# A change to a kernel

A Trainium2 kernel in raw Bass. Each change is traced through the code before it is run; then its result is given, and at the end why.

## The inputs

From the reference program:

~~~python
D_MODEL = 1024
BATCH = 1
SEQ = 256
DEPTH = 2
ATTN_HEADS = 8
HEAD_DIM = 64
ATTN_WIDTH = ATTN_HEADS * HEAD_DIM
CONV_GROUPS = 8
CONV_WIDTH = D_MODEL - ATTN_WIDTH
CONV_KERNEL = 31
MIX_IN = 3 * ATTN_WIDTH + 2 * CONV_WIDTH
ROPE_THETA = 10000.0
MOBA_BLOCK = 256
MOBA_TOPK = 3
MOBA_Q_CHUNK = 32
PEER_HEADS = 8
PEER_NKEYS = 128
PEER_EXPERTS = PEER_NKEYS * PEER_NKEYS
PEER_QDIM = 256
PEER_HALF = PEER_QDIM // 2
PEER_TOPK = 16
PEER_TOK_CHUNK = 128
DEEPNORM_ALPHA = (2 * DEPTH) ** 0.25
DEEPNORM_BETA = (8 * DEPTH) ** -0.25
LN_EPS = 1e-5
kernel_name = "hymba_moba_conformer_peer_deepnorm"
_drawn_inputs = setup_inputs
def setup_inputs(seed: int = 0) -> dict:
    key = jax.random.key(seed)
    ks = jax.random.split(key, 16)
    f32 = jnp.float32
    x = jax.random.normal(ks[0], (BATCH, SEQ, D_MODEL), f32)
    col_scale = jnp.concatenate([
        jnp.ones((2 * ATTN_WIDTH,), f32),
        jnp.full((ATTN_WIDTH,), DEEPNORM_BETA, f32),
        jnp.ones((2 * CONV_WIDTH,), f32)])
    w_in = jax.random.normal(ks[1], (DEPTH, D_MODEL, MIX_IN), f32) * D_MODEL ** -0.5 * col_scale
    conv_w = jax.random.normal(ks[2], (DEPTH, CONV_KERNEL, CONV_WIDTH), f32) * CONV_KERNEL ** -0.5
    conv_b = 0.01 * jax.random.normal(ks[3], (DEPTH, CONV_WIDTH), f32)
    conv_ln_g = 1.0 + 0.01 * jax.random.normal(ks[4], (DEPTH, CONV_WIDTH), f32)
    conv_ln_b = 0.01 * jax.random.normal(ks[5], (DEPTH, CONV_WIDTH), f32)
    w_out = jax.random.normal(ks[6], (DEPTH, D_MODEL, D_MODEL), f32) * D_MODEL ** -0.5 * DEEPNORM_BETA
    ln1_g = 1.0 + 0.01 * jax.random.normal(ks[7], (DEPTH, D_MODEL), f32)
    ln1_b = 0.01 * jax.random.normal(ks[8], (DEPTH, D_MODEL), f32)
    peer_wq = jax.random.normal(ks[9], (DEPTH, D_MODEL, PEER_HEADS * PEER_QDIM), f32) * D_MODEL ** -0.5
    peer_keys = jax.random.normal(ks[10], (DEPTH, PEER_HEADS, 2, PEER_NKEYS, PEER_HALF), f32) * PEER_HALF ** -0.5
    peer_u = jax.random.normal(ks[11], (DEPTH, PEER_EXPERTS, D_MODEL), f32) * D_MODEL ** -0.5
    peer_v = jax.random.normal(ks[12], (DEPTH, PEER_EXPERTS, D_MODEL), f32) * DEEPNORM_BETA
    ln2_g = 1.0 + 0.01 * jax.random.normal(ks[13], (DEPTH, D_MODEL), f32)
    ln2_b = 0.01 * jax.random.normal(ks[14], (DEPTH, D_MODEL), f32)
    return {"x": x, "w_in": w_in, "conv_w": conv_w, "conv_b": conv_b,
            "conv_ln_g": conv_ln_g, "conv_ln_b": conv_ln_b, "w_out": w_out,
            "ln1_g": ln1_g, "ln1_b": ln1_b, "peer_wq": peer_wq, "peer_keys": peer_keys,
            "peer_u": peer_u, "peer_v": peer_v, "ln2_g": ln2_g, "ln2_b": ln2_b}
def setup_inputs(seed=0):
    import zlib
    import numpy as np
    out = dict(_drawn_inputs(seed))
    spreads = {}
    factors = {'conv_b': 2.841, 'conv_ln_g': 3.419, 'conv_ln_b': 3.476}
    for name, (base, spread) in spreads.items():
        noise = np.random.default_rng([zlib.crc32(name.encode()), seed]).standard_normal(out[name].shape)
        drawn = base * np.exp(spread * noise) if base else spread * noise
        out[name] = __import__('jax').numpy.asarray(drawn.astype(out[name].dtype))
    for name, factor in factors.items():
        out[name] = (out[name] * factor).astype(out[name].dtype)
    return out
~~~

## The kernel

This version passes the check below. Parts that the changes do not touch are left out, as marked.

~~~python
from contextlib import ExitStack
import numpy as np
import concourse.bass as bass
from concourse import mybir
P = 128
SEQ, D, DEPTH = 256, 1024, 2
HEADS, DH = 8, 64
AW = HEADS * DH
CW = D - AW
TAPS = 31
PH, NK, TOPK = 8, 128, 16
HC = 2 * PH
ALPHA = (2 * DEPTH) ** 0.25
EPS = 1e-5
SCALE = DH ** -0.5
MASKED = -1e30
LOWEST = -3e38
TT = SEQ // P
KC = D // P
CT = CW // P
PAIRS = HEADS // 2
HALF = D // 2
AG0 = 0
QKV0 = AG0 + 2 * CT
WO0 = QKV0 + 3 * (KC // 2)
WQ0 = WO0 + KC
U0 = WQ0 + HC
V0 = U0 + NK
TILES = V0 + NK
RING = 4
HI_LEAD, LO_LEAD = 3, 2
WHI_LEAD, WLO_LEAD = 2, 1
GROUP = 8
GROUPS = SEQ // GROUP
GROUP_TILES = NK // 2 // GROUPS
TURN_GROUPS = RING // GROUP_TILES
SHIFTS, SHIFTED = 4, 3
STRIP = P // SHIFTS
WINDOW = 288
TAP_STEPS = (2, 8, 8)
assert SHIFTS * TAP_STEPS[-1] == TAPS + 1
PE_SHARE = SHIFTS * TAP_STEPS[0]
REACH = [SHIFTS * (steps - 1) + SEQ for steps in TAP_STEPS]
assert max(REACH) + SHIFTS - 1 <= WINDOW
PER_CHUNK = TAPS + 3
DVE_TAPS = ((0, 0, 4, 3, 4, 4, 4, 3), (4, 6, 4, 6, 2, 0, 6, 4))
assert sum(map(sum, DVE_TAPS)) == 2 * TAPS - PE_SHARE
PROBS_RING = 4
TURNS = NK // RING
LAST = TURNS - 1
TOP_GROUPS = 4
AT_START, AT_NORM = (20, 4), (0, 44)
KEEP_X = 5
SCORE_GROUPS = HC // TOP_GROUPS
PAIR_HEADS = 2
WIDE_TURN, EXP_TURN, CHOSEN_TURN = 7, 8, 14
ADD_LAG, GELU_LAG = RING, RING - 1
G_TURN = TURNS // 2
A_RESTS = ((1, 0, 1, 0),) * 6 + ((1, 1, 1, 0),) * 2
B_RESTS = (0, 1, 1, 0)
C_RESTS = (1, 1, 1)
PARTS = 3
SEG = NK // 2
WIDE, NARROW = 4, 4
WIDE_SUMS = WIDE * TOPK
SUMS = WIDE_SUMS + (TOPK - WIDE) * NARROW
assert (WIDE + 1) * (NARROW + 1) > TOPK
DVE_STEPS = 465
class Signal:
    def __init__(self, ctx, nc, name, per_layer, unit=1, primed=0):
        self.sem = ctx.enter_context(nc.semaphore(name))
        self.per_layer, self.unit, self.primed = per_layer, unit, primed
        self.one = (self.sem, unit)
    def __call__(self, layer, k):
        return self.sem, (layer * self.per_layer + k + self.primed) * self.unit
class Steps:
    def __init__(self, engine, sem, base, per_turn):
        self.engine, self.sem, self.per_turn = engine, sem, per_turn
        self.base, self.n = base, 0
    def __call__(self, instruction):
        instruction.then_inc(self.sem, 1)
        self.n += 1
        return self.n
    def settle(self, n=None):
        self.engine.wait_ge(self.sem, self.base + (self.n if n is None else n))
    def settle_alone(self, held):
        self.settle()
        self.engine.sem_inc(held, 1)
    def turn(self, i, per_turn):
        return Steps(self.engine, self.sem, self.base + self.n + i * per_turn, per_turn)
    def ended(self, turn, turns=1):
        assert turn.n == turn.per_turn, (turn.n, turn.per_turn)
        self.n += turns * turn.n
def build(nc, x_in, stream, keys_t, conv_p, ln_p, rope, causal, x1_dram, out):
    f32, f32r, u32, bf16 = (mybir.dt.float32, mybir.dt.float32r, mybir.dt.uint32,
                            mybir.dt.bfloat16)
    ALU, ACT = mybir.AluOpType, mybir.ActivationFunctionType
    X = mybir.AxisListType.X
    ds = bass.ds
    ctx = ExitStack()
    with ctx:
        start = (nc.sbuf_base + 31) // 32 * 32
        used = [start]
        def place(name, shape, dt=f32, at=None):
            size = int(np.prod(shape[1:])) * (2 if dt == bf16 else 4)
            if at is None:
                at = used[0]
                used[0] += size
            return nc.alloc_sbuf_tensor_at(name, shape, dt, offset=at)
        raw = place("raw", [P, RING, D])
        hi = place("hi", [P, RING, D], f32r)
        lo = place("lo", [P, RING, D], f32r)
        x_at = used[0]
        x = place("x", [P, TT, D])
        gated_a = place("gated_a", [P, PARTS, GROUP, SEG], bf16, at=x_at)
        one_hot = place("onehots", [P, GROUP, 3 * SEG], bf16, at=x_at + 3072)
        i_t = place("i_t", [P, SEQ, 3, 2], bf16, at=x_at + 6144)
        gate_rest = place("gate_rest", [P, PARTS - 1, P], at=x_at)
        used[0] = x_at + 6144 + SEQ * 3 * 2 * 2
        ident = place("ident", [P, P])
        iota = place("iota", [P, P])
        key_block = place("key_blocks", [P, 5, SEG], bf16)
        gate_part = place("gate_part", [P, GROUPS, PARTS, GROUP, 2], bf16)
        xt_at = used[0]
        xt = place("xt", [P, KC, 2, SEQ], f32r)
        ws = place("w_split", [P, RING, 2, SEQ], f32r, at=xt_at)
        ones = place("ones", [P, P])
        ident_b, tri = place("ident_b", [P, P], bf16), place("causal", [P, P], bf16)
        small = place("small", [P, 160])
        act = used[0]
        h = place("h", [P, NK * SEQ])
        assert used[0] <= nc.sbuf_top, used[0]
        h_blocks = h[:, :].rearrange("p (b t) -> p b t", t=SEQ)
        def inside(name, at, shape, dt=f32):
            assert at + int(np.prod(shape[1:])) * 4 <= NK * SEQ * 4
            return place(name, shape, dt, at=act + at)
        ln2_g, ln2_b = inside("ln2_g", 0, [P, D]), inside("ln2_b", 4096, [P, D])
        ln1_g, ln1_b = inside("ln1_g", 8192, [P, D]), inside("ln1_b", 12288, [P, D])
        rope_sb = inside("rope_sb", 16384, [P, TT, 2, DH])
        conv_sb = inside("conv_sb", 18944, [P, CT, TAPS + 3])
        u_pad = inside("u_pad", 19968, [P, CT, WINDOW])
        acc = inside("conv_acc", 24576, [P, CT, SEQ])
        xc = inside("conv_centred", 28672, [P, CT, SEQ])
        sq = inside("conv_squares", 32768, [P, CT, SEQ])
        sg = inside("sigmoid", 36864, [P, CT, SEQ])
        rstd = inside("conv_rstd", 40960, [P, 2, SEQ])
        q_sb = inside("q_rotated", 43008, [P, TT, AW])
        k_sb = inside("k_rotated", 47104, [P, TT, AW])
        m1, m2 = inside("rope_cos_part", 51200, [P, AW]), inside("rope_sin_part", 53248, [P, AW])
        v_sb = inside("v", 55296, [P, TT, AW])
        q_t = inside("q_t", 59392, [P, PAIRS, SEQ])
        k_t = inside("k_t", 63488, [P, PAIRS, SEQ])
        four_taps = inside("four_taps_of_strips", 68608, [P, SHIFTS, SHIFTED * PER_CHUNK - SHIFTS])
        tri_f = inside("causal_f", 67584, [P, P])
        pr = inside("probs", 73728, [P, PROBS_RING, 3 * P])
        p_t = inside("probs_t", 79872, [P, PROBS_RING, 3 * P])
        shifted = [inside(f"shifted_u{n}", at, [P, SHIFTS, WINDOW])
                   for n, at in enumerate((73728, 86016, 90624))]
        spread = [inside(f"spread_taps{n}", at, [P, SHIFTS, TAP_STEPS[n], STRIP])
                  for n, at in enumerate((79872, 95232, 99328))]
        mixed = inside("mixed", 104448, [P, KC, 2, SEQ], f32r)
        res = inside("residual", 120832, [P, TT, D])
        ln_spare = inside("ln_squares_unused", 86016, [P, D])
        qp_t = inside("peer_q_t", 19968, [P, HC, SEQ])
        keys_sb = inside("keys_sb", 67584, [P, HC, NK])
        s_at = (NK * 3 // 4) * SEQ * 4
        s_sb = inside("scores", s_at, [P, TT * HC * NK])
        t0 = s_at + TT * HC * NK * 4
        top_iu = inside("top_index_u", t0 + 2048, [P, TT, HC, TOPK], u32)
        sg_rest = inside("topk_rest", t0 + 4096, [P, TT, TOP_GROUPS, NK])
        top_v = inside("top_values", t0 + 9216, [P, TT, HC, TOPK])
        top_i = inside("top_index", t0 + 11264, [P, TT, HC, TOPK])
        best_v = inside("best_values", t0 + 13312, [P, TT, PH, TOPK])
        best_c = inside("best_places", t0 + 14336, [P, TT, PH, TOPK], u32)
        gate = inside("gates", t0 + 15360, [P, TT, PH, TOPK])
        comb = inside("pair_sums", t0, [P, PAIR_HEADS * TT, SUMS])
        comb_rest = inside("pair_sums_rest", t0 + 4096, [P, PAIR_HEADS * TT, SUMS])
        cmp = inside("place_matches", t0, [P, 2, TT, TOPK, TOPK])
        hit = inside("matched_keys", t0 + 4096, [P, 2, TT, TOPK, TOPK])
        def late(name, n, dt=f32):
            return inside(name, s_at + 1024 * n, [P, TT, PH, TOPK], dt)
        e1, e2, row_u, col_u = late("first_keys", 0), late("second_keys", 1), late("row_place", 2, u32), late("column_place", 3, u32)
        row_f, col_f, narrow_u, narrow_f = late("row_place_f", 4), late("column_place_f", 5), late("narrow_place", 6, u32), late("narrow_place_f", 7)
        is_narrow, place_f = late("is_narrow", 8), late("place_f", 9)
        gate_sum = inside("gate_sums", s_at + 10752, [P, TT, PH])
        gate_inv = inside("gate_inverses", s_at + 10816, [P, TT, PH])
        cut = [0]
        def piece(n):
            cut[0] += n
            assert cut[0] <= 160
            return small[:, cut[0] - n:cut[0]]
        row_max, neg_max, row_sum, row_inv = piece(16), piece(16), piece(16), piece(16)
        ln_sum, ln_mean, ln_squares = piece(2 * TT), piece(TT), piece(TT)
        ln_std, ln_rstd, eps = piece(TT), piece(TT), piece(1)
        strip_sum, strip_part = piece(STRIP), piece(STRIP)
        bank = [ctx.enter_context(nc.psum_tensor(f"bank{n}", [P, 512], f32)) for n in range(8)]
        acc_banks = bank[0:4]
        ring_banks = bank[4:8]
        ag_banks = [bank[2 * c:2 * c + 2] for c in range(CT)]
        conv_banks = {1: bank[5], 2: bank[7], 3: bank[6]}
        mean_bank, var_bank, pt_bank, pv_bank = bank[0], bank[1], bank[4], bank[5]
        score_banks = bank[6:8]
        def signal(name, per_layer, unit=1, primed=0):
            return Signal(ctx, nc, name, per_layer, unit, primed)
        raw_in = [signal(f"raw_in{j}", TILES // RING, 16) for j in range(RING)]
        hi_done = signal("hi_done", TILES)
        lo_done = [signal(f"lo_done{j}", TILES // RING) for j in range(RING)]
        tile_used = signal("tile_used", TILES, primed=RING)
        x_loaded = [signal(f"x_loaded{t}", 1, 16) for t in range(TT)]
        consts_made = signal("consts_made", 1)
        pool_setup = signal("pool_setup", 1)
        x_ready = signal("x_ready", 2 * TT, primed=2 * TT)
        xt_used = signal("first_chunks_used", 1)
        first_summed = signal("first_tokens_summed", 2)
        half_summed = signal("second_tokens_half_summed", 2)
        rope_in, ln1_in = signal("rope_in", 1, 16), signal("ln1_params_in", 2, 16)
        conv_in = signal("conv_params_in", 1, 16)
        keys_in = signal("keys_in", 1, 16)
        ln2_in = signal("ln2_params_in", 2, 16)
        xt_ps, xt_hi, xt_lo = signal("xt_ps", 8), signal("xt_hi", 8), signal("xt_lo", 8)
        sig_done, conv_u = signal("sigmoid_done", CT), signal("conv_u", CT)
        rotated, v_done = signal("rotated", 2 * TT), signal("v_done", TT)
        qk_ps, qk_done = signal("qk_t_ps", 4), signal("qk_t_done", 4)
        sc_ps = signal("scores_ps", HEADS)
        masks_made, eps_made = signal("masks_made", 2), signal("eps_made", 1)
        max_done, exp_done = signal("max_done", HEADS), signal("exp_done", 2 * HEADS)
        pr_done, pt_ps = signal("probs_done", HEADS), signal("probs_t_ps", HEADS)
        pt_done, pv_ps = signal("probs_t_done", HEADS), signal("pv_ps", PAIRS)
        mix_hi, mix_lo = signal("mixed_hi", PAIRS), signal("mixed_lo", PAIRS)
        mix_conv_hi, mix_conv = signal("mixed_conv_hi", CT), signal("mixed_conv", CT)
        acc_done, mean_ps = signal("conv_done", 1), signal("conv_mean_ps", 1)
        centred, sq_done = signal("conv_centred_done", 1), signal("conv_squares_done", 1)
        var_ps, var_done = signal("conv_var_ps", 1), signal("conv_var_done", 1)
        std_done, normed = signal("conv_std_done", 1), signal("conv_normed", CT)
        silu_done = signal("silu_done", CT)
        ln_meaned, ln_squared = signal("ln_mean", 2 * TT), signal("ln_squares", 2 * TT)
        ln_root = signal("ln_root", 2 * TT)
        x1_ready = signal("x1_ready", 2 * TT)
        x1_kept, x1_back = signal("x1_in_dram", TT, 16), signal("x1_back", TT, 16)
        u_kept = signal("u_in_dram", SHIFTED, 16)
        shifted_in = signal("shifted_u_in", SHIFTED * SHIFTS, 16)
        four_taps_in = signal("four_taps_in", SHIFTS, 16)
        strips_summed = signal("strip_sums", SHIFTS - 1)
        spread_made, conv_ps = signal("spread_taps_made", SHIFTED), signal("conv_ps", SHIFTED)
        conv_out = signal("conv_ps_out", 2)
        qp_done, sp_ps = signal("peer_q_done", HC), signal("peer_scores_ps", TT * 4)
        s_done = signal("peer_scores_done", TT * 4)
        best_done, gate_exp = signal("best_done", 1), signal("gate_exp", 1)
        chosen, chosen_ps = signal("chosen", 1), signal("chosen_t_ps", TT)
        tables = signal("chosen_tables", TT)
        n_wide = NK - RING * WIDE_TURN
        u_half, u_added = signal("u_half_kept", n_wide), signal("u_added", n_wide)
        gelu_done = signal("gelu_done", NK, primed=RING)
        hot_done, gated_done = signal("onehots_done", 2 * GROUPS), signal("gated_done", 2 * GROUPS)
        blocks_made = signal("key_blocks_made", 5)
        g_ps, w_done = signal("gate_matrix_ps", 2 * GROUPS), signal("w_done", 2 * GROUPS, primed=2)
        whi_done, wlo_done = signal("w_hi_done", NK), signal("w_lo_done", NK)
        out_done = signal("out_done", 1, 16)
        act_held = ctx.enter_context(nc.semaphore("act_held"))
        pe_held = ctx.enter_context(nc.semaphore("pe_held"))
        dve_held = ctx.enter_context(nc.semaphore("dve_held"))
        pool_held = ctx.enter_context(nc.semaphore("pool_held"))
        dve_steps = ctx.enter_context(nc.semaphore("dve_steps"))
        block = ctx.enter_context(nc.Block())
        @block.sync
        def _(sp):
            def load(turn, rows, j):
                sp.wait_ge(*lo_done[j](0, turn))
                sp.dma_start(raw[:, j, :], stream[ds((RING * rows + j) * P, P), :])\
                  .then_inc(*raw_in[j].one)
            sp.dma_start(raw[:, 0, :], stream[0:P, :]).then_inc(*raw_in[0].one)
            for t in range(TT):
                sp.dma_start(x[:, t, :], x_in[t * P:(t + 1) * P, :]).then_inc(*x_loaded[t].one)
            for j in range(1, RING):
                sp.dma_start(raw[:, j, :], stream[j * P:(j + 1) * P, :]).then_inc(*raw_in[j].one)
            turns = TILES // RING
# ... lines 277 to 307 left out
        def _(pool):
# ... lines 309 to 319 left out
            def diagonal(s):
                return ident[:, s * STRIP:(s + 1) * STRIP]
# ... lines 322 to 330 left out
            for layer in range(DEPTH):
                def w_rest(i, j):
                    pool.wait_ge(*whi_done(layer, RING * i + (j + 1)))
                    nc.gpsimd.tensor_tensor(
                        ws[:, j, 1, :], h[:, ds(i * (RING * SEQ) + j * SEQ, SEQ)],
                        ws[:, j, 0, :].bitcast(f32), ALU.subtract).then_inc(*wlo_done.one)
                with pool.Fori(0, TURNS) as i:
                    for j in range(RING):
                        w_rest(i, j)
        @block.scalar
        def _(act):
# ... lines 342 to 344 left out
            for layer in range(DEPTH):
                def head(turn, j):
                    turn, j = turn + j // RING, j % RING
                    act.wait_ge(*raw_in[j](layer, turn + 1))
                    act.wait_ge(*tile_used(layer, RING * turn + (j - RING + 1)))
                    nc.scalar.activation(hi[:, j, :], raw[:, j, :], ACT.Copy).then_inc(*hi_done.one)
                def x_heads(done):
                    for c in range(4):
                        act.wait_ge(*xt_ps(layer, done + c + 1))
                        nc.scalar.activation(
                            xt[:, 2 * c:2 * c + 2, 0, :],
                            ring_banks[c][:, :].rearrange("p (k t) -> p k t", k=2), ACT.Copy)\
                          .then_inc(*xt_hi.one)
                def root(which, t):
                    act.wait_ge(*ln_meaned(layer, TT * which + t + 1))
                    nc.scalar.activation(ln_spare[:, :], res[:, t, :], ACT.Square,
                                         bias=ln_mean[:, t:t + 1],
                                         accum_out=ln_squares[:, t:t + 1])\
                      .then_inc(*ln_squared.one)
                    act.wait_ge(*ln_squared(layer, TT * which + t + 1))
                    nc.scalar.activation(ln_std[:, t:t + 1], ln_squares[:, t:t + 1], ACT.Sqrt,
                                         scale=1.0 / D, bias=eps[:, :]).then_inc(*ln_root.one)
# ... lines 367 to 373 left out
                def qk_transposed(c):
                    act.wait_ge(*qk_ps(layer, c + 1))
                    nc.scalar.activation((q_t, k_t)[c // 2][:, 2 * (c % 2):2 * (c % 2) + 2, :],
                                         acc_banks[c][:, :]
                                         .rearrange("p (k t) -> p k t", k=2),
                                         ACT.Copy).then_inc(*qk_done.one)
                def kept_columns(n, s=0, width=WINDOW):
                    return x1_dram[0:P, n * WINDOW + s:n * WINDOW + s + width]
                def keep_u(n):
                    act.wait_ge(*conv_u(layer, CT - SHIFTED + n + 1))
                    act.dma_start(kept_columns(n), u_pad[:, CT - SHIFTED + n, :])\
                       .then_inc(*u_kept.one)
                def load_shifted(n):
                    act.wait_ge(*u_kept(layer, n + 1))
                    for s in range(SHIFTS):
                        act.dma_start(shifted[n][s * STRIP:(s + 1) * STRIP, :, 0:REACH[n]],
                                      kept_columns(n, s, REACH[n])
                                      .rearrange("(b c) t -> c b t", c=STRIP))\
                           .then_inc(*shifted_in.one)
# ... lines 393 to 406 left out
                def conv_from_ps(c):
                    act.wait_ge(*conv_ps(layer, c))
                    nc.scalar.activation(acc[:, c, :], conv_banks[c][:, 0:SEQ], ACT.Identity,
                                         scale=1.0, bias=conv_sb[:, c, TAPS:TAPS + 1])\
                      .then_inc(*conv_out.one)
# ... lines 412 to 429 left out
                def probs_transposed(g):
                    act.wait_ge(*pt_ps(layer, g + 1))
                    nc.scalar.activation(p_t[:, g % PROBS_RING, :], pt_bank[:, 0:3 * P], ACT.Copy)\
                      .then_inc(*pt_done.one)
                def pv_heads(pair):
                    act.wait_ge(*pv_ps(layer, pair + 1))
                    nc.scalar.activation(mixed[:, pair, 0, :], pv_bank[:, 0:SEQ], ACT.Copy)\
                      .then_inc(*mix_hi.one)
                def exps(g):
                    act.wait_ge(*max_done(layer, g + 1))
                    slot = g % PROBS_RING
                    for t, (c0, c1) in enumerate(((0, P), (P, 3 * P))):
                        nc.scalar.activation(pr[:, slot, c0:c1], score_banks[g % 2][:, c0:c1],
                                             ACT.Exp, scale=SCALE,
                                             bias=neg_max[:, 2 * g + t:2 * g + t + 1],
                                             accum_out=row_sum[:, 2 * g + t:2 * g + t + 1])\
                          .then_inc(*exp_done.one)
# ... lines 447 to 475 left out
                for g in range(HEADS):
# ... lines 477 to 479 left out
                    if g < 2:
                        head(0, WO0 + 2 + g)
                    if g >= 2 and g % 2 == 0:
                        pv_heads(g // 2 - 1)
                        head(0, WO0 + PAIRS + g // 2 - 1)
# ... lines 485 to 494 left out
                def score_group(c):
                    for t in range(TT):
                        act.wait_ge(*sp_ps(layer, TT * c + t + 1))
                        at = (t * HC + c * TOP_GROUPS) * NK
                        nc.scalar.activation(s_sb[:, at:at + TOP_GROUPS * NK],
                                             ring_banks[(TT * c + t) % 4][:, :], ACT.Copy)\
                          .then_inc(*s_done.one)
                for n in range(WQ0, U0):
# ... lines 503 to 506 left out
                    if n == WQ0 + KEEP_X:
                        act.wait_ge(*x1_ready(layer, 2 * TT))
                        for t in range(TT):
                            act.dma_start(x1_dram[t * P:(t + 1) * P, :], x[:, t, :])\
                               .then_inc(*x1_kept.one)
                    if n > WQ0 and (n - WQ0) % TOP_GROUPS == 0:
                        score_group((n - WQ0) // TOP_GROUPS - 1)
                nc.scalar.preload_act_table(ACT.Gelu)
                def u_block(i, j):
                    return h[:, ds(i * (RING * SEQ) + j * SEQ, SEQ)]
                def late_gelu(i, j):
                    act.wait_ge(*u_added(layer, RING * (i - WIDE_TURN) + (j + 1)))
                    act.sem_inc(act_held, 1)
                    nc.scalar.activation(u_block(i, j), u_block(i, j), ACT.Gelu)\
                      .then_inc(*gelu_done.one)
                def u_turn(i, wide=True, first=False, before_last=None, after_first=None):
                    for j in range(RING):
                        head(i + U0 // RING, j + HI_LEAD)
                        if after_first and j == 1:
                            after_first()
                        if before_last and j == RING - 1:
                            before_last()
                        act.wait_ge(*tile_used(layer, RING * i + (U0 + j + 1)))
# ... lines 530 to 537 left out
                def last_gelus(i):
                    for j in range(RING - GELU_LAG, RING):
                        late_gelu(i, j)
# ... lines 541 to 557 left out
                def w_head(i, j):
                    i, j = i + j // RING, j % RING
                    act.wait_ge(*tile_used(layer, RING * i + (V0 + j - RING + 1)))
                    nc.scalar.activation(ws[:, j, 0, :], h[:, ds(i * (RING * SEQ) + j * SEQ, SEQ)],
                                         ACT.Copy).then_inc(*whi_done.one)
                def first_w_heads():
                    act.wait_ge(*w_done(layer, GROUPS))
                    act.wait_ge(*xt_used(layer, 1))
                    for b in range(WHI_LEAD):
                        nc.scalar.activation(ws[:, b, 0, :], h[:, b * SEQ:(b + 1) * SEQ],
                                             ACT.Copy).then_inc(*whi_done.one)
                u_turn(LAST, before_last=first_w_heads)
                last_gelus(LAST)
                def v_turn(i):
                    for j in range(RING):
                        head(i + V0 // RING, j + HI_LEAD)
                        w_head(i, j + WHI_LEAD)
                with act.Fori(0, G_TURN - 1) as i:
                    v_turn(i)
                for j in range(RING):
                    head(G_TURN - 1 + V0 // RING, j + HI_LEAD)
                    if j + WHI_LEAD == RING:
                        act.wait_ge(*w_done(layer, 2 * GROUPS))
                    w_head(G_TURN - 1, j + WHI_LEAD)
                act.wait_ge(*x1_kept(layer, TT))
                for t in range(TT):
# ... lines 584 to 591 left out
                for j in range(RING):
                    if j + HI_LEAD < RING:
                        head(LAST + V0 // RING, j + HI_LEAD)
                    if j + WHI_LEAD < RING:
                        w_head(LAST, j + WHI_LEAD)
                nc.scalar.preload_act_table(ACT.Sqrt)
                root(1, 0)
# ... lines 599 to 603 left out
        def _(dve):
# ... lines 605 to 619 left out
            for layer in range(DEPTH):
                step = Steps(dve, dve_steps, layer * DVE_STEPS, DVE_STEPS)
                def rest(turn, j):
                    turn, j = turn + j // RING, j % RING
                    dve.wait_ge(*hi_done(layer, RING * turn + (j + 1)))
                    vec.tensor_tensor(lo[:, j, :], raw[:, j, :], hi[:, j, :].bitcast(f32),
                                      ALU.subtract).then_inc(*lo_done[j].one)
                def add_halves(i, j):
                    dve.wait_ge(*u_half(layer, RING * (i - WIDE_TURN) + (j + 1)))
                    here = h[:, ds(i * (RING * SEQ) + j * SEQ, SEQ)]
                    vec.tensor_tensor(here, ring_banks[j][:, 0:SEQ], here, ALU.add)\
                       .then_inc(*u_added.one)
                def x_rests(done):
                    for c in range(4):
                        dve.wait_ge(*xt_hi(layer, done + c + 1))
                        vec.tensor_tensor(xt[:, 2 * c:2 * c + 2, 1, :],
                                          ring_banks[c][:, :].rearrange("p (k t) -> p k t", k=2),
                                          xt[:, 2 * c:2 * c + 2, 0, :].bitcast(f32),
                                          ALU.subtract).then_inc(*xt_lo.one)
                def layer_norm(which, gain, shift, last):
                    halves = [slice(c * HALF, (c + 1) * HALF) for c in range(2)]
                    def summed(t, c):
                        cols = halves[c]
                        step(vec.scalar_tensor_tensor(
                            res[:, t, cols], x[:, t, cols], ALPHA, acc_banks[2 * t + c][:, :],
                            ALU.mult, ALU.add,
                            accum_out=ln_sum[:, 2 * t + c:2 * t + c + 1]))
# ... lines 647 to 656 left out
                    def scaled_shift(t):
                        dve.wait_ge(*ln_root(layer, TT * which + t + 1))
                        step(vec.reciprocal(ln_rstd[:, t:t + 1], ln_std[:, t:t + 1]))
                        step.settle()
                        for cols in halves:
                            vec.scalar_tensor_tensor(
                                x[:, t, cols], x[:, t, cols], ln_rstd[:, t:t + 1],
                                shift[:, cols], ALU.mult, ALU.add).then_inc(*last.one)
# ... lines 665 to 762 left out
                def row_maxima(g):
                    dve.wait_ge(*sc_ps(layer, g + 1))
                    for t, (c0, c1) in enumerate(((0, P), (P, 3 * P))):
                        step(vec.reduce_max(row_max[:, 2 * g + t:2 * g + t + 1],
                                            score_banks[g % 2][:, c0:c1], X))
                    step.settle()
                    vec.tensor_scalar(neg_max[:, 2 * g:2 * g + 2], row_max[:, 2 * g:2 * g + 2],
                                      -SCALE, None, ALU.mult).then_inc(*max_done.one)
# ... lines 771 to 780 left out
                def pv_rests(pair):
                    dve.wait_ge(*mix_hi(layer, pair + 1))
                    vec.tensor_tensor(mixed[:, pair, 1, :], pv_bank[:, 0:SEQ],
                                      mixed[:, pair, 0, :].bitcast(f32), ALU.subtract)\
                       .then_inc(*mix_lo.one)
                def conv_rest(c):
                    dve.wait_ge(*mix_conv_hi(layer, c + 1))
                    vec.tensor_tensor(mixed[:, PAIRS + c, 1, :], sq[:, c, :],
                                      mixed[:, PAIRS + c, 0, :].bitcast(f32), ALU.subtract)\
                       .then_inc(*mix_conv.one)
# ... lines 791 to 816 left out
                for g in range(HEADS):
                    if g + 1 < HEADS:
                        normalise(g + 1)
                    if g + 2 < HEADS:
                        row_maxima(g + 2)
                    if g >= 2 and g % 2 == 0:
                        pv_rests(g // 2 - 1)
                    if g < 3:
# ... lines 825 to 834 left out
                def more_rests(count):
                    for n in range(made[0], made[0] + count):
                        rest(0, n)
                        if n - ADD_LAG >= U0 + RING * WIDE_TURN:
                            add_halves((n - ADD_LAG - U0) // RING, n % RING)
                    made[0] += count
# ... lines 841 to 894 left out
                def whole(t):
                    return t[:, :, :, :]
# ... lines 897 to 929 left out
                for e in range(PH):
                    for half, place in enumerate((row_f, col_f)):
                        step(vec.tensor_tensor(
                            cmp[:, half], place[:, :, e, :][:, :, :, None].to_broadcast(
                                [P, TT, TOPK, TOPK]), number, ALU.is_equal))
                    more_rests(C_RESTS[0])
# ... lines 936 to 993 left out
                def u_rest(i, j, alone=False):
                    rest(i + U0 // RING, j + LO_LEAD)
                    if not alone:
                        add_halves(i + (j + LO_LEAD) // RING - ADD_LAG // RING,
                                   (j + LO_LEAD) % RING)
                def u_rests(i):
                    for j in range(RING):
                        u_rest(i, j)
# ... lines 1002 to 1023 left out
                def gate_block(seg, i, k):
                    dve.wait_ge(*g_ps(layer, seg * GROUPS + TURN_GROUPS * i + (k + 1)))
                    here = h_blocks[:, seg * SEG:(seg + 1) * SEG,
                                    ds(i * (TURN_GROUPS * GROUP) + k * GROUP, GROUP)]
                    src = (acc_banks, ring_banks)[seg][k % 2][:, :]
                    vec.tensor_tensor(here, src.rearrange("p (t b) -> p b t", b=SEG), here,
                                      ALU.mult).then_inc(*w_done.one)
                def gate_turn(seg, i, following, first=False):
                    for k in range(TURN_GROUPS):
# ... lines 1033 to 1036 left out
                        for j in range(GROUP_TILES):
                            if seg == 0:
                                u_rest(i + G_TURN, GROUP_TILES * k + j, first and k == 0)
                            else:
                                rest(i + V0 // RING, GROUP_TILES * k + j + LO_LEAD)
                            if after and j == 0:
                                gated(*after)
                one_hots(0, 0, 0)
# ... lines 1045 to 1070 left out
        def _(pe):
# ... lines 1072 to 1076 left out
            for layer in range(DEPTH):
                def keep_clock(count, t):
                    for n in range(count):
                        c, k = n % 4, n // 4 % 2
                        mm(ring_banks[c][:, k * SEQ + t * P:k * SEQ + (t + 1) * P],
                           ident_b[:, :], tri[:, :], start=True, stop=True)
# ... lines 1083 to 1094 left out
                def weight(part, slot, k):
                    return (hi, lo)[part][:, slot, k * P:(k + 1) * P]
                def tile_by_x(slot, dst):
                    for k in range(KC):
                        mm(dst, weight(0, slot, k), xt[:, k, 0, :], start=k == 0, stop=False)
                        mm(dst, weight(0, slot, k), xt[:, k, 1, :], start=False, stop=False)
                        last = mm(dst, weight(1, slot, k), xt[:, k, 0, :], start=False,
                                  stop=k == KC - 1)
                    last.then_inc(*tile_used.one)
                def first_by_x(n0, dsts, before):
                    for n, dst in enumerate(dsts, n0):
                        pe.wait_ge(*hi_done(layer, n + 1))
                        for k in range(KC):
                            if n == n0 and k % 2 == 0:
                                pe.wait_ge(*xt_hi(layer, before + k // 2 + 1))
                            mm(dst, weight(0, n % RING, k), xt[:, k, 0, :], start=k == 0,
                               stop=False)
                    for n, dst in enumerate(dsts, n0):
                        for k in range(KC):
                            if n == n0 and k % 2 == 0:
                                pe.wait_ge(*xt_lo(layer, before + k // 2 + 1))
                            mm(dst, weight(0, n % RING, k), xt[:, k, 1, :], start=False,
# ... lines 1117 to 1122 left out
                def tokens_by_tile(t, slot, stationary, chunks, banks, first, final):
                    for n, (k, col, c) in enumerate(chunks):
                        dst, cols = banks[c][:, :], slice(col, col + HALF)
                        begin = first and n < len(banks)
                        end = final and n >= len(chunks) - len(banks)
                        mm(dst, stationary(0, t, k), hi[:, slot, cols], start=begin, stop=False)
                        mm(dst, stationary(0, t, k), lo[:, slot, cols], start=False, stop=False)
                        last = mm(dst, stationary(1, t, k), hi[:, slot, cols], start=False,
                                  stop=end)
                    return last
                def by_tile(slot, stationary, chunks, banks, first, final):
                    for t in range(TT):
                        last = tokens_by_tile(t, slot, stationary, chunks, banks[t], first, final)
                    last.then_inc(*tile_used.one)
                def last_tiles(wait, stationary):
                    halves = [(0, 0, 0), (0, HALF, 1)]
                    def piece_of(t, j, chunks):
                        return tokens_by_tile(
                            t, j, lambda part, t, k: stationary(part, t, j), chunks,
                            model_banks[t], False, j == RING - 1)
# ... lines 1143 to 1153 left out
                def x_part(part, t, k):
                    return xt[:, k, part, t * P:(t + 1) * P]
                def mixed_part(part, t, k):
                    return mixed[:, k, part, t * P:(t + 1) * P]
# ... lines 1158 to 1169 left out
                early = 2 if layer else 1
                first_by_x(AG0, [ag_banks[0][e][:, 0:SEQ] for e in range(early)], 0)
                for n in range(AG0 + early, QKV0):
                    pe.wait_ge(*lo_done[n % RING](layer, n // RING + 1))
                    tile_by_x(n % RING, ag_banks[(n - AG0) // 2][(n - AG0) % 2][:, 0:SEQ])
                def conv_chunk(n):
                    pe.wait_ge(*spread_made(layer, n + 1))
                    pe.wait_ge(*shifted_in(layer, SHIFTS * (n + 1)))
                    dst = conv_banks[CT - SHIFTED + n]
                    for k in range(TAP_STEPS[n]):
                        for b in range(SHIFTS):
                            last = mm(dst[b * STRIP:(b + 1) * STRIP, 0:SEQ], spread[n][:, b, k, :],
                                      shifted[n][:, b, SHIFTS * k:SHIFTS * k + SEQ],
                                      start=k == 0, stop=k == TAP_STEPS[n] - 1)
                    last.then_inc(*conv_ps.one)
                def qkv_tile(n):
                    g, m = (n - QKV0) // 4, (n - QKV0) % 4
                    pe.wait_ge(*lo_done[n % RING](layer, n // RING + 1))
                    by_tile(n % RING, x_part, [(2 * m, 0, 0), (2 * m + 1, HALF, 0)],
                            [[bank[2 * g]], [bank[2 * g + 1]]], m == 0, m == 3)
                for m in range(KC):
                    if m % 4 == 0:
                        pe.wait_ge(*conv_u(layer, m // 4 + 1))
                    qkv_tile(QKV0 + m)
                    if m == 0:
                        pe.wait_ge(*conv_u(layer, CT))
                    if m in (0, 2, 4):
                        conv_chunk(m // 2)
                    if m == KC - 2:
                        qk_transposed(0)
                        qk_transposed(1)
                def scores(g):
                    if g >= 2:
                        pe.wait_ge(*exp_done(layer, 2 * (g - 1)))
                    dst = score_banks[g % 2]
                    rows = slice(DH * (g % 2), DH * (g % 2) + DH)
                    mm(dst[:, 0:P], ident_b[:, :], tri[:, :], start=True, stop=False)
                    mm(dst[:, 0:P], q_t[rows, g // 2, 0:P], k_t[rows, g // 2, 0:P],
                       start=False, stop=True)
                    mm(dst[:, P:3 * P], q_t[rows, g // 2, P:2 * P], k_t[rows, g // 2, :],
                       start=True, stop=False)
                    mm(dst[:, 2 * P:3 * P], ident_b[:, :], tri[:, :], start=False, stop=True)\
                      .then_inc(*sc_ps.one)
                def probs_transposed(g):
                    pe.wait_ge(*pr_done(layer, g + 1))
                    if g >= 1:
                        pe.wait_ge(*pt_done(layer, g))
                    for c in range(3):
                        last = nc.tensor.transpose(pt_bank[:, c * P:(c + 1) * P],
                                                   pr[:, g % PROBS_RING, c * P:(c + 1) * P],
                                                   ident[:, :])
                    last.then_inc(*pt_ps.one)
                def weighted_values(pair):
                    if pair:
                        pe.wait_ge(*mix_lo(layer, pair))
                    for e in range(2):
                        g = 2 * pair + e
                        pe.wait_ge(*pt_done(layer, g + 1))
                        rows, cols = slice(DH * e, DH * e + DH), slice(g * DH, (g + 1) * DH)
                        mm(pv_bank[rows, 0:SEQ], v_sb[:, 0, cols],
                           p_t[:, g % PROBS_RING, 0:2 * P], start=True, stop=False)
                        last = mm(pv_bank[rows, P:SEQ], v_sb[:, 1, cols],
                                  p_t[:, g % PROBS_RING, 2 * P:3 * P], start=False, stop=True)
                    last.then_inc(*pv_ps.one)
                def conv_project(c, t):
                    n = WO0 + c
                    pe.wait_ge(*mix_conv(layer, c + 1))
                    pe.wait_ge(*lo_done[n % RING](layer, n // RING + 1))
                    last = tokens_by_tile(t, n % RING, mixed_part,
                                          [(PAIRS + c, 0, 0), (PAIRS + c, HALF, 1)],
                                          model_banks[t], c == 0, False)
                    if t == TT - 1:
                        last.then_inc(*tile_used.one)
                pe.wait_ge(*qk_done(layer, 2))
                pe.wait_ge(*conv_out(layer, 2))
                pe.wait_ge(*acc_done(layer, 1))
                for c in range(CT):
                    last = mm(mean_bank[:, 0:SEQ], ones[:, :], acc[:, c, :], start=c == 0,
                              stop=c == CT - 1)
                last.then_inc(*mean_ps.one)
                qkv_tile(WO0 - 4)
                pe.wait_ge(*sq_done(layer, 1))
                for c in range(CT):
                    last = mm(var_bank[:, 0:SEQ], ones[:, :], sq[:, c, :], start=c == 0,
                              stop=c == CT - 1)
                last.then_inc(*var_ps.one)
                qkv_tile(WO0 - 3)
                qk_transposed(2)
                qk_transposed(3)
                qkv_tile(WO0 - 2)
                pe.wait_ge(*qk_done(layer, 4))
                scores(0)
                scores(1)
                qkv_tile(WO0 - 1)
                conv_project(0, 0)
                pe.wait_ge(*v_done(layer, TT))
                for g in range(HEADS):
                    probs_transposed(g)
                    if g + 2 < HEADS:
                        scores(g + 2)
                    if g >= 2 and g % 2 == 0:
                        weighted_values(g // 2 - 1)
                    if g + 1 < HEADS:
                        conv_project((g + 1) // TT, (g + 1) % TT)
                def attention_ready(c):
                    n = WO0 + CT + c
                    if c == 1:
                        weighted_values(PAIRS - 1)
                    pe.wait_ge(*mix_lo(layer, c + 1))
                    pe.wait_ge(*lo_done[n % RING](layer, n // RING + 1))
                last_tiles(attention_ready, lambda part, t, c: mixed_part(part, t, c))
                def key_scores(c):
                    pe.wait_ge(*qp_done(layer, TOP_GROUPS * (c + 1)))
                    pe.wait_ge(*keys_in(layer, 1))
                    for t in range(TT):
                        if c >= 2:
                            pe.wait_ge(*s_done(layer, TT * (c - 2) + t + 1))
                        for k in range(TOP_GROUPS):
                            g = TOP_GROUPS * c + k
                            last = mm(ring_banks[(TT * c + t) % 4][:, k * NK:(k + 1) * NK],
                                      qp_t[:, g, t * P:(t + 1) * P], keys_sb[:, g, :],
                                      start=True, stop=True)
                        last.then_inc(*sp_ps.one)
                transpose_x(x1_ready, 0, AT_NORM)
                first_by_x(WQ0, [acc_banks[e][:, 0:SEQ] for e in range(2)], 4)
                for n in range(WQ0 + 2, U0):
                    pe.wait_ge(*lo_done[n % RING](layer, n // RING + 1))
                    if n >= WQ0 + 4:
                        pe.wait_ge(*qp_done(layer, n - WQ0 - 3))
                    tile_by_x(n % RING, acc_banks[(n - WQ0) % 4][:, 0:SEQ])
                    if n > WQ0 and (n - WQ0) % TOP_GROUPS == 0:
                        key_scores((n - WQ0) // TOP_GROUPS - 1)
                def u_ready(i, j):
                    pe.wait_ge(*lo_done[j](layer, i + (U0 // RING + 1)))
                def u_tile(i, j):
                    u_ready(i, j)
                    pe.wait_ge(*gelu_done(layer, RING * i + (j - RING + 1)))
                    tile_by_x(j, ring_banks[j][:, 0:SEQ])
                def wide_u_tile(i, j, bank_free, last_of_x=False):
                    u_ready(i, j)
                    pe.wait_ge(*bank_free)
                    dst = ring_banks[j]
                    for k in range(KC):
                        w_hi, w_lo = hi[:, j, k * P:(k + 1) * P], lo[:, j, k * P:(k + 1) * P]
                        both = xt[:, k, :, :].rearrange("p s t -> p (s t)")
                        if k:
                            mm(dst[:, 0:SEQ], w_lo, xt[:, k, 0, :], start=False, stop=False)
                        last = mm(dst[:, :], w_hi, both, start=k == 0, stop=k == KC - 1)
                        if k == 0:
                            last = mm(dst[:, 0:SEQ], w_lo, xt[:, k, 0, :], start=False, stop=False)
                        if last_of_x and k == WHI_LEAD - 1:
                            last.then_inc(*xt_used.one)
                    last.then_inc(*tile_used.one)
                def later_u_tile(i, j, last_of_x=False):
                    wide_u_tile(i, j, u_added(layer, RING * (i - WIDE_TURN) + (j - RING + 1)),
                                last_of_x)
                def gate_matrices(seg, i, k):
                    pe.wait_ge(*gated_done(layer, seg * GROUPS + TURN_GROUPS * i + (k + 1)))
                    pe.wait_ge(*w_done(layer, seg * GROUPS + TURN_GROUPS * i + (k - 1)))
                    for t in range(GROUP):
                        dst = (acc_banks, ring_banks)[seg][k % 2][:, t * SEG:(t + 1) * SEG]
                        for part in range(PARTS):
                            last = mm(dst, one_hot[:, t, SEG:], gated_a[:, part, t, :],
                                      start=part == 0, stop=part == PARTS - 1)
                    last.then_inc(*g_ps.one)
                for j in range(RING):
                    pe.wait_ge(*s_done(layer, TT * (SCORE_GROUPS - 2) + j + 1))
                    u_tile(0, j)
                    if j == 0:
                        key_scores(SCORE_GROUPS - 1)
                with pe.Fori(1, WIDE_TURN) as i:
                    for j in range(RING):
                        u_tile(i, j)
                for j in range(RING):
                    wide_u_tile(WIDE_TURN, j,
                                gelu_done(layer, RING * (WIDE_TURN - 1) + (j + 1)))
                with pe.Fori(WIDE_TURN + 1, CHOSEN_TURN) as i:
                    for j in range(RING):
                        later_u_tile(i, j)
                pe.wait_ge(*chosen(layer, 1))
                for t in range(TT):
                    for c, src in enumerate((e1, e2, gate)):
                        last = nc.tensor.transpose(
                            bank[t][:, c * P:(c + 1) * P],
                            src[:, t].rearrange("p g k -> p (g k)"), ident[:, :])
                    last.then_inc(*chosen_ps.one)
                with pe.Fori(CHOSEN_TURN, G_TURN) as i:
                    for j in range(RING):
                        later_u_tile(i, j)
                with pe.Fori(0, TURNS - G_TURN - 1) as i:
                    for j in range(RING):
                        if j % GROUP_TILES == 0:
                            gate_matrices(0, i, j // GROUP_TILES)
                        later_u_tile(i + G_TURN, j)
                for j in range(RING):
                    if j % GROUP_TILES == 0:
                        gate_matrices(0, TURNS - G_TURN - 1, j // GROUP_TILES)
                    later_u_tile(LAST, j, j == RING - 1)
                def v_part(j):
                    return lambda part, t, k: ws[:, j, part, t * P:(t + 1) * P]
                def v_turn(i, first=False, gates=False):
                    for j in range(RING):
                        if gates and j % GROUP_TILES == 0:
                            gate_matrices(1, i, j // GROUP_TILES)
                        v_ready(i, j)
                        by_tile(j, v_part(j), [(0, 0, 0), (0, HALF, 1)], model_banks,
                                first and j == 0, False)
                def v_ready(i, j):
                    pe.wait_ge(*lo_done[j](layer, i + (V0 // RING + 1)))
                    pe.wait_ge(*wlo_done(layer, RING * i + (j + 1)))
                pe.wait_ge(*u_added(layer, n_wide - 2))
                v_turn(0, first=True, gates=True)
                with pe.Fori(1, G_TURN) as i:
                    v_turn(i, gates=True)
                with pe.Fori(G_TURN, LAST) as i:
                    v_turn(i)
                last_tiles(lambda j: v_ready(LAST, j), lambda part, t, j: v_part(j)(part, t, 0))
def rope_table():
    inv = np.power(np.float32(10000.0), -np.arange(0, DH, 2, dtype=np.float32) / DH)
    ang = np.arange(SEQ, dtype=np.float32)[:, None] * inv[None, :].astype(np.float32)
    cos, sin = np.cos(ang), np.sin(ang)
    both = np.stack([np.concatenate([cos, cos], 1), np.concatenate([-sin, sin], 1)], 1)
    return both.reshape(TT, P, 2, DH).transpose(1, 0, 2, 3).astype(np.float32)
def causal_table():
    tri = np.where(np.arange(P)[None, :] <= np.arange(P)[:, None], 0.0, MASKED)
    return np.concatenate([tri, np.zeros((P, P)), tri], 1).astype(np.float32)
def kernel(x, w_in, conv_w, conv_b, conv_ln_g, conv_ln_b, w_out, ln1_g, ln1_b,
           peer_wq, peer_keys, peer_u, peer_v, ln2_g, ln2_b):
    import concourse.bacc as bacc
    from concourse.bass_utils import run_bass_kernel_spmd
    w_in, w_out, peer_wq, peer_u, peer_v = map(np.asarray, (w_in, w_out, peer_wq, peer_u, peer_v))
    L = DEPTH
    ag = w_in[:, :, 3 * AW:].reshape(L, KC, P, 2, CT, P).transpose(0, 4, 3, 2, 1, 5)
    qkv = w_in[:, :, :3 * AW].reshape(L, KC // 2, 2, P, 3, AW).transpose(0, 4, 1, 3, 2, 5)
    wq = peer_wq.reshape(L, KC, P, HC, P).transpose(0, 3, 2, 1, 4)
    u = peer_u.reshape(L, NK, NK, KC, P).transpose(0, 1, 4, 3, 2)
    stream = np.concatenate([ag.reshape(L, -1, D), qkv.reshape(L, -1, D), w_out,
                             wq.reshape(L, -1, D), u.reshape(L, -1, D),
                             peer_v.reshape(L, -1, D)], axis=1).reshape(-1, D)
    keys_t = np.asarray(peer_keys).transpose(0, 4, 1, 2, 3).reshape(L * P, HC * NK)
    conv_p = np.concatenate([np.asarray(conv_w), np.asarray(conv_b)[:, None],
                             np.asarray(conv_ln_g)[:, None], np.asarray(conv_ln_b)[:, None]], 1)
    conv_p = conv_p.reshape(L, TAPS + 3, CT, P).transpose(0, 3, 2, 1).reshape(L * P, -1)
    ln_p = np.stack([np.asarray(a) for a in (ln1_g, ln1_b, ln2_g, ln2_b)], 1).reshape(L * 4, D)
    arrays = {
        "x": np.asarray(x).reshape(SEQ, D), "stream": stream, "keys_t": keys_t, "conv_p": conv_p,
        "ln_p": ln_p, "rope": rope_table().reshape(P, -1), "causal": causal_table(),
    }
    arrays = {name: np.ascontiguousarray(a) for name, a in arrays.items()}
    nc = bacc.Bacc("TRN2", target_bir_lowering=False, num_devices=1)
    args = [nc.dram_tensor(f"in_{name}", a.shape, mybir.dt.float32, kind="ExternalInput").ap()
            for name, a in arrays.items()]
    result = nc.dram_tensor("result", (SEQ, D), mybir.dt.float32, kind="ExternalOutput").ap()
    x1_dram = nc.dram_tensor("x1_kept", (SEQ, D), mybir.dt.float32, kind="Internal").ap()
    build(nc, *args, x1_dram, result)
    r = run_bass_kernel_spmd(nc, [{f"in_{name}": a for name, a in arrays.items()}], core_ids=[0])
    return np.asarray(r.results[0]["result"]).reshape(1, SEQ, D)
~~~

## The check

Each version is built for the chip and then run in the instruction-level simulator with its race detector on. The run must end, and the outputs must be finite and agree with the reference within bounds. A version can fail by a data race, a semaphore race, a deadlock, NaN or inf, wrong values, a read of memory that it has not written, or a refusal by the build. The simulator fills memory that was never written with NaN and refuses most reads of bytes that still belong to an earlier tile.

## Change 1, to the kernel above

~~~diff
--- before.py
+++ after.py
@@ -121,9 +121,10 @@
         iota = place("iota", [P, P])
         key_block = place("key_blocks", [P, 5, SEG], bf16)
         gate_part = place("gate_part", [P, GROUPS, PARTS, GROUP, 2], bf16)
+        used[0] += 384
         xt_at = used[0]
         xt = place("xt", [P, KC, 2, SEQ], f32r)
-        ws = place("w_split", [P, RING, 2, SEQ], f32r, at=xt_at)
+        ws = place("w_split", [P, RING, 2, SEQ], f32r, at=xt_at + 256)
         ones = place("ones", [P, P])
         ident_b, tri = place("ident_b", [P, P], bf16), place("causal", [P, P], bf16)
         small = place("small", [P, 160])
@@ -1317,7 +1318,7 @@
                         last = mm(dst[:, :], w_hi, both, start=k == 0, stop=k == KC - 1)
                         if k == 0:
                             last = mm(dst[:, 0:SEQ], w_lo, xt[:, k, 0, :], start=False, stop=False)
-                        if last_of_x and k == WHI_LEAD - 1:
+                        if last_of_x and k == WHI_LEAD:
                             last.then_inc(*xt_used.one)
                     last.then_inc(*tile_used.one)
                 def later_u_tile(i, j, last_of_x=False):
~~~

### Trace

1. The hunks.
 - `used[0] += 384` before `xt_at` moves `xt`, `ws`, `ones`, `ident_b`, `tri`, `small` and `h` up 384 bytes per partition.
 - `ws` (8192 bytes) now starts at `xt_at + 256`.
 - `xt_used` is incremented at `k == WHI_LEAD` (k = 2) instead of k = 1, in the last wide u tile only.

2. Space, in bytes per partition.
 - `raw`, `hi`, `lo`: 3 × 16384 = 49152.
 - The x region ends at 6144 + 3072 = 9216, giving 58368.
 - `ident` and `iota` add 1024 (59392), `key_block` 640 (60032), `gate_part` 3072 (63104).
 - The new gap adds 384 (63488), `xt` 16384 (79872), `ones` 512, `ident_b` and `tri` 512, `small` 640 (81536), `h` 131072, giving 212608 above `start`.
 - The Trainium skill's SBUF page gives about 208 KiB usable after the DMA scratch, 212992 bytes. That leaves 384 bytes for `start`, whose value is not printed. A base up to 384 fits `assert used[0] <= nc.sbuf_top`; some doubt remains here. The shifts are multiples of 32, so 4-byte alignment holds.

3. Geometry relative to `xt_at`. Chunk k of `xt` is [2048k, 2048k+2048).
 - Slot b of `ws` has hi at [256+2048b, 1280+2048b) and lo at [1280+2048b, 2304+2048b).
 - Slot 0: hi 256–1280, lo 1280–2304, touching chunks 0 and 1.
 - Slot 1: hi 2304–3328, lo 3328–4352, touching chunk 1 and the first 256 bytes of chunk 2.
 - Slot 2: 4352–6400, chunks 2 and 3. Slot 3: 6400–8448, chunks 3 and 4.
 - The end 8448 is below 16384, so `ones` is untouched.

4. Do early `ws` writes meet the last u tile's reads? `first_w_heads` writes hi of slots 0 and 1 after `act.wait_ge(*xt_used(layer, 1))`. Pool then writes lo of the same slots after `whi_done`, reaching byte 4352 in chunk 2. With the old increment at k = 1 that would have touched unread data. The new one is on k = 2, where `if k:` issues the `w_lo` matmul first and `last` is then `mm(dst[:, :], w_hi, both, ...)`, the final reader of chunk 2. The TensorE page says matmuls start and complete in program order, so this increment covers chunks 0, 1 and 2. Reads of k = 3..7 start at byte 6144, above 4352. Closed.

5. Could slot 2 or 3 be written while chunks 2–4 are still read? Slot 2's hi comes from `w_head(0, 2)` in `v_turn`, whose own wait is `tile_used` at V0 + 2 - 4 + 1 = V0 - 1, not covering the last tile. Before it, in the same j = 0 trip, `head(V0 // RING, 3)` waits `tile_used` at V0 + 3 - 4 + 1 = V0, hence the last u tile, whose `tile_used` sits on its k = 7 matmul. ACT waits in order, so slot 2 follows all `xt` reads. Slot 3 follows later, and Pool's lo writes follow `whi_done` 3 and 4. The new overlap with chunk 4 is ordered too.

6. Middle trips: for i ≥ 1 slot reuse waits `tile_used` of the tile four back in `w_head`, and Pool waits the matching `whi_done`. The slots are disjoint from each other, so a uniform shift changes nothing there.

7. Does layer 1's `xt` write overtake reads of `ws`? `x_heads` waits `xt_ps`, incremented in `transpose_x`, whose body is left out. It writes both token halves of two chunks at once, and PE issues those transposes after `last_tiles`; PE completes in order, so the last `ws` reads precede them. Chunk 4, newly shared, is under the same gate.

8. Counts and deadlock. `last_of_x` is true once per layer (`j == RING - 1`), so `xt_used` still gets one increment per layer and `per_layer` is 1. k = 2 is not 7, so `tile_used` does not share the instruction. While ACT waits there, does PE need ACT? The last tile needs `lo_done`, whose hi head is issued three tiles ahead, and `u_added` of tile (LAST-1, 3), whose DVE add follows `u_half`; part of `u_turn` is left out, but the wait is in the same place and released one chunk later in the same unblocked matmul run. No new cycle.

9. Other uses: `ws` is read by `v_part` and `w_rest` under its own name, after its writes. No f32r or bitcast shape changes.

10. The riskiest new access is Pool's lo write of slot 1 into chunk 2, closed by the increment at `k == WHI_LEAD`. The only remaining doubt is the unseen `sbuf_base` against 384 spare bytes. The forecast is a pass.

Verdict before the run: it passes the check (chance of passing: 85 in 100).

### Result

The version passed the check. It also gave the right result on a Trainium2 chip.

## Why change 1 passed

A near version failed with a data race:

~~~text
RaceCondition: Single-core race (core 0)
WRITE(w_split_62) without proper synchronization with prior op READ(xt_61) which is PE instruction #4151, but this WRITE is only synchronized with PE instructions through #4150.
Prior Instruction I-7593 :  PE Matmult out=[dt.float32@bank7_set:[[512, 128], [1, 256]]] in=[dt.float32r@xt_61_set+1024:[[4096, 128], [1, 256]], dt.float32r@lo_51_set+3328:[[4096, 128], [1, 128]]] start_tensor_calc=False stop_tensor_calc=False tile_size=(128, 128) tile_position=(0, 0) 
[cut]
~~~

From that version to this one:

~~~diff
--- before.py
+++ after.py
@@ -1319,5 +1319,5 @@
                         if k == 0:
                             last = mm(dst[:, 0:SEQ], w_lo, xt[:, k, 0, :], start=False, stop=False)
-                        if last_of_x and k == WHI_LEAD - 1:
+                        if last_of_x and k == WHI_LEAD:
                             last.then_inc(*xt_used.one)
                     last.then_inc(*tile_used.one)
~~~

The riskiest place is slot 1 of `ws`. At `at=xt_at + 256` its lo half covers bytes 3328 to 4352 of the `xt` region, and chunk 2 begins at 4096, so 256 bytes are shared. Pool's `w_rest(0, 1)` writes that half once `whi_done` reaches 2. ACT's `first_w_heads` gives those increments after `act.wait_ge(*xt_used(layer, 1))`.

The line that keeps this right is `if last_of_x and k == WHI_LEAD:`. It attaches the increment to the wide matmul of k = 2, the last reader of chunk 2. The rule is from the Trainium skill's TensorE page: matmuls complete in program order.

The near version had `k == WHI_LEAD - 1`. Its message names a READ at `xt_61_set+1024`, which is element 1024, byte 4096, the start of chunk 2. The other operand `lo_51_set+3328` is 3 × 1024 + 256: slot 3, k = 2, the `w_lo` matmul. That is PE `#4151`, while the WRITE of `w_split_62` was ordered only through `#4150`, the wide matmul of k = 1. The printed part of the message does not name the writing instruction; by the code it is Pool's lo write of slot 1, the only write released by `xt_used` alone that passes byte 4096.

Slots 2 and 3 wait on `tile_used` at V0, through the preceding `head`.

The trace in hindsight. The forecast was right, for the right cause. Step 4 decided it: the early writes end at byte 4352 and the k = 2 increment covers chunk 2; the near version's message bears this out. The space sum recounts to 212608 with 384 bytes spare under 212992; the build passing settles the open doubt about `start`. Step 7 rested on the left-out body of `transpose_x` and on the partly left-out `last_tiles`; step 8 rested partly on the left-out part of `u_turn`. The run shows no race or deadlock there.

To carry over. When a buffer aliased onto another is moved by an offset, recompute in bytes which chunks of the old tensor the earliest writes now reach, and check that the releasing increment sits on the last matmul that reads any of these chunks, or on a later one.
